# A change to a kernel

A Trainium2 kernel in raw Bass. Each change is traced through the code before it is run; then its result is given, and at the end why.

## The inputs

From the reference program:

~~~python
D_MODEL = 1024
BATCH = 1
SEQ = 256
DEPTH = 1
CHUNK = 64
Q_BLOCK = 128
EPS = 1e-6
FOX_HEADS = 4
FOX_DIM = 128
GDN_HEADS = 4
GDN_DK = 128
GDN_DV = 128
GDN_CONV = 4
SB_HEADS = 4
SB_DIM = 128
MEM_TOKENS = 256
MEM_HEADS = 4
MEM_DIM = 128
D_FF = 2816
FFN_CONV = 3
N_BRANCH = 3
FOX_W = FOX_HEADS * FOX_DIM
GDN_KW = GDN_HEADS * GDN_DK
GDN_VW = GDN_HEADS * GDN_DV
SB_W = SB_HEADS * SB_DIM
MEM_W = MEM_HEADS * MEM_DIM
IN_SPLITS = (
    FOX_W, FOX_W, FOX_W, FOX_HEADS,
    GDN_KW, GDN_KW, GDN_VW, GDN_HEADS, GDN_HEADS, GDN_VW,
    SB_W, SB_W, SB_W,
    N_BRANCH * D_MODEL,
)
N_IN = sum(IN_SPLITS)
RET_WIDTH = D_MODEL // 2
RET_HEADS = 4
RET_HEAD_DIM = RET_WIDTH // RET_HEADS
CONV_WIDTH = D_MODEL - RET_WIDTH
CONV_GROUPS = 8
CONV_K = 3
MIX_WIDTH = RET_WIDTH + CONV_WIDTH
IN_COLS = 4 * RET_WIDTH + 3 * CONV_WIDTH
CHUNK_2 = 128
ROPE_BASE = 10000.0
N_GROUPS = 8
EXPERTS_PER_GROUP = 8
N_EXPERTS = N_GROUPS * EXPERTS_PER_GROUP
TOP_K = 2
MOE_BLOCK = 128
def setup_inputs(seed=0):
    out = dict(first_inputs(seed))
    for name, value in second_inputs(seed + 1).items():
        if name != "x":
            out[name + "_2"] = value
    return out
def setup_inputs(seed=0):
    import zlib
    import numpy as np
    out = dict(_drawn_inputs(seed))
    spreads = {}
    factors = {'fox_qnorm': 5.192,
     'fox_knorm': 7.632,
     'gdn_onorm': 3.56,
     'gate_bias': 8.0,
     'norm_xq': 8.0,
     'norm_mem': 8.0,
     'mq_norm': 8.0,
     'mk_norm': 8.0,
     'ffn_conv_b': 4.565,
     'ret_gn_w_2': 5.577,
     'norm2_w_2': 3.207,
     'router_g_b_2': 8.0,
     'router_e_b_2': 8.0,
     'final_norm_w_2': 2.845}
    for name, (base, spread) in spreads.items():
        noise = np.random.default_rng([zlib.crc32(name.encode()), seed]).standard_normal(out[name].shape)
        drawn = base * np.exp(spread * noise) if base else spread * noise
        out[name] = __import__('jax').numpy.asarray(drawn.astype(out[name].dtype))
    for name, factor in factors.items():
        out[name] = (out[name] * factor).astype(out[name].dtype)
    return out
~~~

## The kernel

This version passes the check below. Parts that the changes do not touch are left out, as marked.

~~~python
from contextlib import ExitStack
import numpy as np
import concourse.bass as bass
from concourse import mybir
ALU = mybir.AluOpType
ACT = mybir.ActivationFunctionType
F32 = mybir.dt.float32
I32 = mybir.dt.int32
BF16 = mybir.dt.bfloat16
F32R = mybir.dt.float32r
AX = mybir.AxisListType.X
P = 128
T = 256
TT = T // P
D = 1024
DC = D // P
# ... lines 17 to 22 left out
GROUP = 4
NG = E // GROUP
MAXPASS = T // CAP
# ... lines 26 to 33 left out
def columns(*parts):
    at, n = {}, 0
    for name, width in parts:
        at[name] = slice(n, n + width)
        n += width
    return at, n
C1, NC1 = columns(("ident", P), ("ones", 256), ("inv1024", P), ("eps", 1), ("before", P), ("slots", CAP),
# ... lines 41 to 45 left out
SM, NSM = columns(("norm_mix", DC), ("norm_xq", DC), ("norm_mem", DC), ("norm_ffn", DC), ("norm1", DC),
                  ("norm2", DC), ("final", DC), ("fox_q", 1), ("fox_k", 1), ("gdn_o", 1), ("mq", 1), ("mk", 1),
                  ("ret_gn", H), ("gate_b", 3 * DC), ("gdn_conv", 48), ("ffn_conv", 6 * FC), ("ffn_b", 2 * FC),
                  ("conv2", 12), ("rows", 3))
UNITS = [f"{_w}{_u}" for _w in ("gq", "gk", "gv", "gz", "fq", "fk", "fv", "sq", "sk", "sv") for _u in range(2)]
for _b in "acb":
    UNITS += [f"g{_b}00", f"g{_b}01", f"o{_b}_0", f"g{_b}10", f"g{_b}11", f"o{_b}_1"]
UNITS += [f"{_w}{_u}" for _w in ("out0", "out1", "mk", "mq", "mv", "mo_") for _u in range(2)]
UNITS += ["U0", "U1"]
for _j in range(FC // 2):
# ... lines 56 to 62 stand in the diff
            if name not in sems:
                sems[name] = ctx.enter_context(nc.semaphore(name))
            return sems[name]
        WORDS = 57000
        arena_at = -(-nc.sbuf_base // 32) * 32
        arena = ctx.enter_context(nc.sbuf_tensor("arena", [P, WORDS], F32))
        psum = ctx.enter_context(nc.psum_tensor("psum", [P, 8, 512], F32))
        warm_out = ctx.enter_context(nc.sbuf_tensor("warm_out", [P, 16], F32))
        n_iter_i = ctx.enter_context(nc.sbuf_tensor("n_iter_i", [P, 1], I32))
        def half(v, w=T):
            return v.rearrange("p (a b) -> p a b", b=w)
        def placed(name, at, shape, dtype=F32):
            assert at + int(np.prod(shape)) <= WORDS, (name, at, shape)
            t = nc.alloc_sbuf_tensor_at(name, [P, *shape], dtype, offset=arena_at + 4 * at)
            return t[(slice(None),) * (1 + len(shape))]
        def rounded(name, at, *shape):
            return placed(name, at, shape, F32R)
        def carve(stage, at, *parts):
            tensors = {}
            for name, *shape in parts:
                tensors[name] = placed(f"{stage}_{name}", at, shape)
                at += int(np.prod(shape))
            return tensors, at
        A, FREE = carve("a", 0, ("gdn_qk", H, 2, T), ("gdn_v", H, T), ("kd", 2 * H, 2, P), ("k_in", 2 * H, P),
                        ("k_tail", 2 * H, P), ("eg", H, T))
        RING = FREE
        raw = carve("w", RING, ("raw", RAW, UNIT))[0]["raw"]
# ... lines 90 to 93 left out
        B, LATE = carve("all", RINGS_END, ("c1", NC1), ("sm", NSM), ("rb", 72), ("x", DC, T), ("h", DC, T), ("h_lo", DC, T),
                        ("sq", DC, T))
        c1, sm, rb, x, h, sq = (B[k] for k in ("c1", "sm", "rb", "x", "h", "sq"))
        H_AT = LATE - 3 * DC * T
        h_high, h_low = rounded("h_high", H_AT, DC, T), rounded("h_low", H_AT + DC * T, DC, T)
        AB, _ = carve("a", LATE, ("t", 2 * H, P), ("u", 2 * H, P), ("fox_q", H, T), ("fox_k", H, T), ("fox_v", TT, 512),
# ... lines 100 to 102 left out
        A["tmp"] = carve("a", _ - DC * ROWS_W, ("tmp", 512))[0]["tmp"]
        A["h"] = carve("a", LATE, ("h", DC, T))[0]["h"]
        A["lm"], A["xx"] = (half(sq[:, 4 * i:4 * i + 4, :].rearrange("p a b -> p (a b)"), P) for i in range(2))
        A["gsb"] = half(sq[:, 4:8, :].rearrange("p a b -> p (a b)"), 512)
        A["tmp2"] = carve("a", LATE, ("tmp2", 4, 512))[0]["tmp2"]
# ... lines 108 to 110 left out
        yb = rounded("yb_high", LATE + 9 * W4, H, T), rounded("yb_low", LATE + 8 * W4, H, T)
        A["mixed"] = carve("a", 0, ("mixed", DC, T))[0]["mixed"]
        mixed = rounded("mixed_high", 3 * W4, DC, T), rounded("mixed_low", 5 * W4, DC, T)
        M, _ = carve("m", LATE, ("mem", DC, T), ("hm_hi", DC, T), ("hm_lo", DC, T), ("q", H, T), ("k", H, T), ("v", TT, 512),
# ... lines 115 to 117 left out
        F, _ = carve("f", LATE + DC * T, ("y", 3, 2, T), ("sa", 3, T), ("act", 2, T), ("act_hi", 4, T), ("act_lo", 4, T),
# ... lines 119 to 122 left out
        R, _ = carve("r", LATE, ("cat", DC, T), ("q", H, T), ("k", H, T), ("kraw", H, T), ("v", TT, 512), ("qraw", H, T),
                     ("g", H, T), ("gb", H, T), ("gc", H, T), ("pt", 2, 384))
        R["c2"] = carve("r", 0, ("c2", NC2))[0]["c2"]
        cat = rounded("cat_high", LATE + 2 * W4, DC, T), rounded("cat_low", LATE + 4 * W4, DC, T)
        R_G = LATE + DC * T + 6 * W4
        R_END = -(-_ // 8) * 8
        r_gained = rounded("r_gained_high", R_G, DC, T), rounded("r_gained_low", R_END, DC, T)
        X, X_END = carve("x", LATE, ("lg", TT, 72), ("one_g", TT, 8), ("el", TT, E), ("r", TT, 64),
                     ("gate", TT, E), ("member", TT, E), ("rank", TT, E), ("htok", TT, D), ("s", TT, GROUP * CAP),
                     ("sg", TT, GROUP * P), ("xt", DC, P), ("sil", P), ("act", P), ("actT", P), ("yb", T),
                     ("scat", T), ("count", 80))
# ... lines 134 to 139 stand in the diff
            return c1[base:base + rows, s.start + lo:s.start + lo + n]
        def S_(name, i=0, base=0, rows=P):
            c = SM[name].start + i
            return sm[base:base + rows, c:c + 1]
        ident = C("ident")
        class Banks:
            def __init__(self, name, banks):
                self.banks, self.name, self.units = banks, name, {}
            def fill(self, pe, unit):
# ... lines 149 to 153 left out
                return psum[:, self.banks[b], :]
# ... lines 155 to 159 left out
            def wait(self, eng, unit):
                n = self.units[unit]
                eng.wait_ge(*self.full(unit))
                return psum[:, self.banks[n % len(self.banks)], :]
# ... lines 164 to 170 left out
        E_W, E_END = carve("e", 0, *((f"{nm}{b}", *shape) for b in range(2)
                                 for nm, shape in (("gu", (DC, 2, 512)), ("dn", (4, D)))))
        assert E_END == RINGS_END
        E_W["gu2"] = carve("e", X_END, ("gu2", DC, 2, 512))[0]["gu2"]
        E_W["dn2"] = carve("e", H_AT + DC * T, ("dn2", 4, D))[0]["dn2"]
        E_W["gu3_lo"] = carve("e", RINGS_END + C1_EARLY, ("gu3_lo", DC // 2, 2, 512))[0]["gu3_lo"]
        E_W["gu3_hi"] = carve("e", H_AT - DC * T, ("gu3_hi", DC // 2, 2, 512))[0]["gu3_hi"]
        E_W["dn3"] = carve("e", X_END + 2 * SLOT, ("dn3", 4, D))[0]["dn3"]
        expert_dn = [E_W[f"dn{j}"] for j in range(GROUP)]
# ... lines 180 to 196 left out
        NORMS = ("mix", "mem", "xq", "ffn", "n1", "n2", "final")
        def quarter(name, q):
            return 4 * NORMS.index(name) + q + 1
# ... lines 200 to 209 left out
        def _(pe):
# ... lines 211 to 218 left out
            def chunk_of(pair, *at):
                return [v[(slice(None), *at)] for v in pair]
            HI = (h_high, h_low)
            def split_input(name):
                return "input_low", lambda k: quarter(name, k // 2)
# ... lines 224 to 229 left out
            def unit(name, src=HI, ready=None, order=range(DC)):
                w, seen = parts(name, DC), [0]
                ps = half(proj.fill(pe, name))
                for i in range(2):
                    for k in order:
                        chunk_ready(ready, k, seen)
                        last = product(ps[:, i, :], chunk_of(w, k, slice(i * P, (i + 1) * P)), chunk_of(src, k, slice(None)),
# ... lines 237 to 239 left out
            def unit_tok(name, src=HI):
                w = parts(name, DC)
                ps = half(proj.fill(pe, name))
                for t in range(TT):
                    for k in range(DC):
                        last = product(ps[:, t, :], chunk_of(src, k, slice(t * P, (t + 1) * P)), chunk_of(w, k, slice(None)),
# ... lines 246 to 248 left out
            def unit_o(tile, u, src, ready):
# ... lines 250 to 252 left out
                for i in range(2):
                    n = 2 * (u % 2) + i
                    for k in range(H):
                        chunk_ready((ready, lambda k: k + 1) if u == 0 else None, k, seen)
                        last = product(ps[:, i, :], chunk_of(w, k, slice(n * P, (n + 1) * P)), chunk_of(src, k, slice(None)),
# ... lines 258 to 260 left out
            def mean_square(name, first=0, last=DC):
                ps = aux.fill(pe, f"ms_{name}") if first == 0 else psum[:, 4 + aux.units[f"ms_{name}"] % 4, :]
                for k in range(first, last):
                    pe.wait_ge(sem("squares"), quarter(name, k // 2))
                    ins = mm(ps[:, 0:T], C("inv1024"), sq[:, k, :], start=(k == 0), stop=(k == DC - 1))
                if last == DC:
                    aux.filled(ins, f"ms_{name}")
            def head_sums(name, ready, src, width, weights="inv128", heads=range(H)):
                for hd in heads:
                    ps = aux.fill(pe, f"{name}{hd}")
                    pe.wait_ge(sem(ready), hd + 1)
                    aux.filled(mm(ps[:, 0:width], C(weights, n=P), src(hd), start=True, stop=True), f"{name}{hd}")
# ... lines 273 to 288 left out
            for unit_name, rows_of in (("tok", ((0, 64), (1, 64))), ("tok_beta", ((2, 32),))):
                ps = aux.fill(pe, unit_name)
                for t in range(TT):
                    for j, (row, base) in enumerate(rows_of):
                        o = (len(rows_of) * t + j) * H
                        last = mm(ps[:, o:o + H], A["rows"][base:base + H, row, t * P:(t + 1) * P],
                                  ident[base:base + H, base:base + H], start=True, stop=True)
                aux.filled(last, unit_name)
            for q in range(2):
                ps = half(aux.fill(pe, f"decay{q}"))
                for i in range(2):
                    hd = 2 * q + i
                    last = mm(ps[:, i, :], C("sel", H, hd * 256, P, 64), A["rows"][64:64 + H, 0, :], start=True, stop=True)
# ... lines 302 to 306 left out
            for t in range(TT):
                for nm, src, ready in (("k", lambda hd: A["gdn_qk"][:, hd, 1, t * P:(t + 1) * P], "gdn_k"),
# ... lines 309 to 311 left out
                    for hd in range(H):
                        last = nc.tensor.transpose(ps[:, hd * P:(hd + 1) * P], src(hd), ident)
# ... lines 314 to 343 left out
            def pv(name, hd, ready, pt, v):
                ps = aux.fill(pe, f"{name}{hd}")
                pe.wait_ge(sem(ready), hd + 1)
                mm(ps[:, 0:T], v[:, 0, hd * P:(hd + 1) * P], pt[:, hd % 2, 0:T], start=True, stop=False,
                   skip_group_check=True)
                aux.filled(mm(ps[:, P:T], v[:, 1, hd * P:(hd + 1) * P], pt[:, hd % 2, T:384], start=False, stop=True,
                              skip_group_check=True), f"{name}{hd}")
# ... lines 351 to 360 left out
            def sb_sums(hd):
# ... lines 362 to 367 left out
                mm(ps[:, T:384], C("tri"), lk[:, T:384], start=False, stop=True,
                   skip_group_check=True).then_inc(sem("sb_sum"), 1)
# ... lines 370 to 459 left out
            def gate(b, hf, p):
                unit(f"g{b}{hf}{p}")
            def o_unit(b, hf, p, src, ready):
                unit_o(f"o{b}", 2 * hf + p, src, ready)
            def branch(b, src, ready, steps):
# ... lines 465 to 469 left out
                for hf in range(2):
                    for p in range(2):
                        gate(b, hf, p)
                        step()
                    for p in range(2):
                        o_unit(b, hf, p, src, ready)
# ... lines 476 to 486 left out
            branch("b", yb, "yb", [])
# ... lines 488 to 505 left out
            def mem_turn(hd):
                ps = aux.fill(pe, f"mpt{hd}")
                pe.wait_ge(sem("mem_p"), hd + 1)
                for kb in range(2):
                    for t in range(TT):
                        last = nc.tensor.transpose(ps[:, kb * T + t * P:kb * T + (t + 1) * P],
                                                   M["s"][:, hd % 2, t * T + kb * P:t * T + (kb + 1) * P], ident)
# ... lines 513 to 530 left out
            def up(c):
# ... lines 532 to 535 left out
                for g in range(2):
                    for k in range(DC):
                        chunk_ready(ready, k, seen)
                        last = product(ps[:, g, :], chunk_of(w, k, slice(g * P, (g + 1) * P)),
                                       chunk_of(f_gained if c < 2 else HI, k, slice(None)), k == 0, k == DC - 1)
# ... lines 541 to 547 left out
            def down(j):
                w = parts(f"D{j}", 2)
                ends = j == FC // 2 - 1
                steps = [(c, n) for c in range(2) for n in range(DC)]
                for c, n in sorted(steps, key=lambda step: step[1] // 2) if ends else steps:
                    if n == 0:
                        pe.wait_ge(sem("ffn_act"), 2 * j + c + 1)
                    last = product(down_ps[n // 2][:, n % 2, :], chunk_of(w, c, slice(n * P, (n + 1) * P)),
                                   chunk_of((act_high, act_low), (2 * j + c) % 4, slice(None)),
                                   j == 0 and c == 0 and n % 2 == 0, ends and c == 1, skip_group_check=True)
# ... lines 558 to 561 left out
                done[f"D{j}"] = aux.full("down3") if ends else (sem("ffn_act_used"), 2 * j + 2)
# ... lines 563 to 580 left out
            pe.wait_ge(sem("input_low"), quarter("n1", 3))
# ... lines 582 to 613 left out
                for t in range(TT):
                    mm(router_ps[t], h[:, k, t * P:(t + 1) * P], X["router_w"][:, k, :], start=(k == 0), stop=False)
            for t in range(TT):
                aux.filled(mm(router_ps[t], C("ones", 1, 0, P), rb[0:1, :], start=False, stop=True), f"router{t}")
            for t in range(TT):
                for hf in range(2):
                    ps = proj.fill(pe, f"htok{t}{hf}")
                    for i in range(4):
                        last = nc.tensor.transpose(ps[:, i * P:(i + 1) * P], h[:, 4 * hf + i, t * P:(t + 1) * P], ident)
# ... lines 623 to 630 stand in the diff
            ps = aux.fill(pe, "rank")
            mm(ps[:, 0:E], C("before"), X["member"][:, 0, :], start=True, stop=True)
            mm(ps[:, E:2 * E], C("ones", n=P), X["member"][:, 0, :], start=True, stop=False)
            mm(ps[:, E:2 * E], C("before"), X["member"][:, 1, :], start=False, stop=True)
            mm(ps[:, 2 * E:3 * E], C("ones", n=P), X["member"][:, 0, :], start=True, stop=False)
            aux.filled(mm(ps[:, 2 * E:3 * E], C("ones", n=P), X["member"][:, 1, :], start=False, stop=True), "rank")
            keep_x(2, 3)
            pe.wait_ge(sem("zeroed"), 1)
            pe.wait_ge(sem("ranked"), 1)
            pe.wait_ge(sem("n_iter"), 1)
            n_iter = pe.value_load(n_iter_i[0:1, 0:1], min_val=NG, max_val=NG * MAXPASS)
            def gate_up(i, j):
                pe.wait_ge(sem(f"gu_loaded{j}"), gu_landed(j, i))
                for k in range(DC):
                    for s in range(4):
                        last = mm(half(psum[32 * s:32 * s + 32, GU_BANK[j % 2], 0:256], P),
                                  X["xt"][:, k, CAP * j:CAP * (j + 1)],
                                  expert_gu(j, k)[:, :, s * P:(s + 1) * P], start=(k == 0), stop=(k == DC - 1))
                last.then_inc(sem("gate_up"), 1)
            with pe.Fori(0, n_iter) as i:
                pe.wait_ge(sem("placed"), i + 1)
                for c in range(DC):
                    for t in range(TT):
                        last = mm(psum[:, 4 + c // 4, (c % 4) * P:(c % 4 + 1) * P], X["htok"][:, t, c * P:(c + 1) * P],
# ... lines 655 to 660 left out
                gate_up(i, 0)
                gate_up(i, 1)
                for j in range(GROUP):
                    q = i * GROUP + (j + 1)
                    if j >= 2:
                        gate_up(i, j)
                    if j == 0:
                        pe.wait_ge(sem("places"), i + 1)
                    for t in range(TT):
                        last = nc.tensor.transpose(psum[:, 7, 256 + t * P:256 + (t + 1) * P],
                                                   X["sg"][:, t, j * P:(j + 1) * P], ident)
                    last.then_inc(sem("scatter"), 1)
                    pe.wait_ge(sem("e_act"), q)
                    nc.tensor.transpose(psum[:, GU_BANK[j % 2], 256:384], X["act"], ident).then_inc(sem("e_turned"), 1)
                    pe.wait_ge(sem("e_actT"), q)
                    pe.wait_ge(sem("scatter_kept"), q)
                    pe.wait_ge(sem(f"dn_loaded{j}"), (i + 1) * 16)
                    for c in range(4):
                        for s in range(4):
                            last = mm(psum[32 * s:32 * s + 32, 7, 0:256], X["actT"][:, CAP * c:CAP * (c + 1)],
# ... lines 681 to 699 stand in the diff
            ac = nc.scalar.activation
            def link(ins):
                chain[0] += 1
                ins.then_inc(sem("act_chain"), 1)
                act.wait_ge(sem("act_chain"), chain[0])
            warmed = [0]
            def warm(function):
                n = warmed[0]
                ac(warm_out[0:1, n:n + 1], c1[0:1, C1["eps"]], function)
                warmed[0] += 1
            def root(unit, out, n=T):
                ps = aux.wait(act, unit)[:, 0:n]
                ps = ps if n == T else half(ps)
                link(ac(out, ps, ACT.Sqrt, bias=C("eps")))
                aux.release(act, unit)
                act.sem_inc(sem("root_ready"), 1)
            def squares(name, src, ready):
                for q in range(DC // 2):
                    act.wait_ge(*ready(q))
                    ac(sq[:, 2 * q:2 * q + 2, :], src[:, 2 * q:2 * q + 2, :], ACT.Square).then_inc(sem("squares"), 1)
# ... lines 720 to 723 left out
            def gained_high(name, src, ready, gain, dst):
                for k in range(DC):
                    if k % 2 == 0:
                        act.wait_ge(*ready(k // 2))
                    ac(dst[:, k, :], src[:, k, :], ACT.Copy, scale=S_(gain, k)).then_inc(sem("gained_high"), 1)
# ... lines 729 to 738 left out
            squares("mix", x, lambda q: (sem("x_loaded"), 16))
            ahead(UNITS[0], 0)
            warm(ACT.Sqrt)
# ... lines 742 to 745 left out
            cv = lambda ch, tap: S_("gdn_conv", 4 * ch + tap)
            def conv_dst(ch):
                return A["gdn_qk"][:, ch % H, ch // H, :] if ch < 2 * H else A["gdn_v"][:, ch % H, :]
            for nm, first in (("gq", 0), ("gk", H), ("gv", 2 * H)):
                for u in range(2):
                    ps = half(proj.wait(act, f"{nm}{u}"))
                    for i in range(2):
                        ch = first + 2 * u + i
                        last = ac(conv_dst(ch), ps[:, i, :], ACT.Copy, scale=cv(ch, 3))
# ... lines 755 to 758 left out
            ac(rw[0:H, 4, :], ps[0:H, 0:T], ACT.Abs, bias=S_("rows", 0, 0, H))
            ac(rw[64:64 + H, 4, :], ps[64:64 + H, 0:T], ACT.Abs, bias=S_("rows", 2, 64, H))
            link(ac(rw[32:32 + H, 2, :], ps[32:32 + H, 0:T], ACT.Sigmoid))
            ac(rw[0:H, 4, :], rw[0:H, 4, :], ACT.Exp, scale=-1.0)
            ac(A["st"][64:64 + H, 30:31], S_("rows", 1, 64, H), ACT.Exp)
            link(ac(rw[64:64 + H, 4, :], rw[64:64 + H, 4, :], ACT.Exp, scale=-1.0))
            ac(rw[0:H, 5, :], rw[0:H, 4, :], ACT.Ln, bias=1.0)
            ac(rw[64:64 + H, 5, :], rw[64:64 + H, 4, :], ACT.Ln, bias=1.0).then_inc(sem("rows_ln"), 1)
# ... lines 767 to 772 left out
            for hd in range(H):
# ... lines 774 to 776 left out
                ac(sq[:, 2 * hd:2 * hd + 2, :], A["gdn_qk"][:, hd, :, :], ACT.Square).then_inc(sem("gdn_sq"), 1)
# ... lines 778 to 807 left out
            for hd in range(H):
                ac(sq[:, hd, :], A["fox_q"][:, hd, :], ACT.Square).then_inc(sem("fox_sq_q"), 1)
            for hd in range(H):
                ac(sq[:, H + hd, :], A["fox_k"][:, hd, :], ACT.Square).then_inc(sem("fox_sq_k"), 1)
# ... lines 812 to 819 left out
            def sb_evac(u):
# ... lines 821 to 824 left out
                else:
                    c = slice(2 * (u % 2), 2 * (u % 2) + 2)
                    link(ac(A["sb_q" if nm == "sq" else "sb_k"][:, c, :], ps, ACT.Copy, scale=SCALE if nm == "sq" else 1.0))
# ... lines 828 to 832 left out
            for t in range(TT):
                ps = aux.wait(act, f"turn_k{t}")
                for hd in range(H):
                    un = t * H + hd
                    ac(A["k_in"][:, un, :], ps[:, hd * P:(hd + 1) * P], ACT.Copy, scale=A["tok"][:, t, 16 + hd:17 + hd])
                    last = ac(A["k_tail"][:, un, :], ps[:, hd * P:(hd + 1) * P], ACT.Copy,
                              scale=A["tok"][:, t, 4 + hd:5 + hd])
                aux.emptied(last, f"turn_k{t}")
                ps = aux.wait(act, f"turn_v{t}")
                for hd in range(H):
                    un = t * H + hd
                    last = ac(A["v_in"][:, un, :], ps[:, hd * P:(hd + 1) * P], ACT.Copy,
                              scale=A["tok"][:, t, 8 + hd:9 + hd])
# ... lines 846 to 848 left out
            def solve_evac(lv, t):
                ps = aux.wait(act, f"x{lv}{t}")
                for hd in range(H):
                    un = t * H + hd
                    last = ac(A["xx"][:, un, :], ps[:, hd * P:(hd + 1) * P], ACT.Copy,
                              scale=A["tok"][:, t, 8 + hd:9 + hd])
# ... lines 855 to 857 left out
            def softmax_exp(buf, st, pre, hd, spans):
                act.wait_ge(sem(f"{pre}_max"), hd + 1)
                for t, (lo, n) in enumerate(spans):
                    last = ac(buf[:, hd % 2, lo:lo + n], buf[:, hd % 2, lo:lo + n], ACT.Exp,
                              bias=st[:, 8 * (hd % 2) + 2 + t:8 * (hd % 2) + 3 + t],
                              accum_out=st[:, 8 * (hd % 2) + 4 + t:8 * (hd % 2) + 5 + t])
# ... lines 864 to 895 left out
            def sb_log(hd):
# ... lines 897 to 904 left out
                ac(w, w, ACT.Ln, bias=1.0).then_inc(sem("sb_ln"), 1)
# ... lines 906 to 909 left out
            def gates(b, hf, p):
                if hf and not p:
                    ahead(f"o{b}_0")
                ps = half(proj.wait(act, f"g{b}{hf}{p}"))
# ... lines 914 to 916 left out
                for i in range(2):
                    br = "abc".index(b)
                    last = ac(A["gsb"][:, n % 2, i * T:(i + 1) * T], ps[:, i, :], ACT.Sigmoid,
                              bias=S_("gate_b", br * DC + hf * 4 + 2 * p + i))
# ... lines 921 to 934 left out
            for hd in range(H):
                ac(sq[:, hd, :], A["gdn_v"][:, hd, :], ACT.Square).then_inc(sem("gdn_osq"), 1)
# ... lines 937 to 945 left out
            squares("mem", M["mem"], lambda q: (sem("mem_loaded"), 16))
# ... lines 947 to 969 left out
            for u in range(2):
                ps = proj.wait(act, f"mq{u}")
                ac(M["sq_q"][:, 2 * u:2 * u + 2, :], half(ps), ACT.Square)
# ... lines 973 to 979 left out
            warm(ACT.Sqrt)
# ... lines 981 to 986 left out
            def mem_exp(hd):
# ... lines 988 to 990 left out
                for t in range(TT):
                    last = ac(M["s"][:, hd % 2, t * T:(t + 1) * T], ps[:, t, :], ACT.Exp, bias=st[:, 2 + t:3 + t],
                              accum_out=st[:, 4 + t:5 + t])
# ... lines 994 to 996 left out
            warm(ACT.Exp)
# ... lines 998 to 1008 left out
            squares("ffn", x, added(1))
            ahead("mo_1")
            warm(ACT.Sqrt)
# ... lines 1012 to 1015 left out
            def tap(c):
                if c >= 4 and c % 2 == 0:
                    ahead(f"D{c // 2 - 2}")
# ... lines 1019 to 1025 left out
                for g in range(2):
                    ch = g * FC + c
                    last = ac(F["y"][:, c % 3, g, :], ps[:, g, :], ACT.Identity, bias=S_("ffn_b", ch),
                              scale=S_("ffn_conv", 3 * ch + 2))
# ... lines 1030 to 1039 left out
            ahead(f"D{FC // 2 - 2}")
            act.wait_ge(sem("normed"), chunks("ffn"))
            gained_high("n1", x, added(2), "norm1", r_gained[0])
            squares("n1", x, added(2))
            ahead(f"D{FC // 2 - 1}")
# ... lines 1045 to 1051 left out
            warm(ACT.Sqrt)
# ... lines 1053 to 1084 left out
            for hd in range(H):
# ... lines 1086 to 1088 left out
                ac(sq[:, hd, :], R["qraw"][:, hd, :], ACT.Square).then_inc(sem("ret_d2"), 1)
            ahead("u21")
            for u in range(2):
                act.wait_ge(sem("conv_in"), u + 1)
                for i in range(2):
                    ch = 2 * u + i
                    last = ac(R["cat"][:, H + ch, :], R["gc"][:, ch, :], ACT.Copy, scale=S_("conv2", 3 * ch + 2))
# ... lines 1096 to 1112 left out
            squares("n2", x, added(3))
            warm(ACT.Sqrt)
            root("ms_n2", sq[:, 0, :])
            for t in range(TT):
                for hf in range(2):
                    ps = proj.wait(act, f"htok{t}{hf}")
                    ac(X["htok"][:, t, hf * 512:(hf + 1) * 512], ps, ACT.Copy).then_inc(sem("htok"), 1)
            warm(ACT.Exp)
            act.wait_ge(sem("group_max"), 1)
            for t in range(TT):
                last = ac(X["r"][:, t, 8:16], X["lg"][:, t, 0:8], ACT.Exp, bias=X["r"][:, t, 1:2],
                          accum_out=X["r"][:, t, 2:3])
# ... lines 1125 to 1127 left out
            warm(ACT.Silu)
            act.wait_ge(sem("n_iter"), 1)
            n_iter = act.value_load(n_iter_i[0:1, 0:1], min_val=NG, max_val=NG * MAXPASS)
            with act.Fori(0, n_iter) as i:
                act.wait_ge(sem("xt_lo"), i + 1)
                ac(X["xt"][:, 0:4, :], half(psum[:, 4, :], P), ACT.Copy).then_inc(sem("xt_lo_kept"), 1)
                for j in range(GROUP):
                    q = i * GROUP + (j + 1)
                    act.wait_ge(sem("gate_up"), q)
                    ac(X["sil"], psum[:, GU_BANK[j % 2], 0:P], ACT.Silu).then_inc(sem("e_silu"), 1)
                    act.wait_ge(sem("scatter"), q)
# ... lines 1139 to 1150 stand in the diff
            chain = [0]
            def link(ins):
                chain[0] += 1
                ins.then_inc(sem("dve_chain"), 1)
                dve.wait_ge(sem("dve_chain"), chain[0])
            roots = [0]
            def inverse_root(rs):
                roots[0] += 1
                dve.wait_ge(sem("root_ready"), roots[0])
                link(V.reciprocal(rs, rs))
            def normalise(name, src, dst, gain, parts=None):
                rs = sq[:, 0, :]
                inverse_root(rs)
                def low_part(q):
                    c = slice(2 * q, 2 * q + 2)
                    dve.wait_ge(sem("input_high"), quarter(name, q))
                    V.tensor_tensor(parts[1][:, c, :], dst[:, c, :], parts[0][:, c, :].bitcast(F32),
                                    ALU.subtract).then_inc(sem("input_low"), 1)
                for k in range(DC):
                    last = V.scalar_tensor_tensor(dst[:, k, :], src[:, k, :], S_(gain, k), rs, ALU.mult, ALU.mult)
# ... lines 1171 to 1179 left out
            def gained_low(name, src, gain, parts, k):
                dve.wait_ge(sem("gained_high"), gained(name, k))
                V.scalar_tensor_tensor(parts[1][:, k, :], src[:, k, :], S_(gain, k), parts[0][:, k, :].bitcast(F32),
# ... lines 1183 to 1202 left out
            V.tensor_scalar(A["st"][:, 24:25], S_("fox_q"), SCALE, None, ALU.mult)
# ... lines 1204 to 1206 left out
            for nm, first in (("gq", 0), ("gk", H), ("gv", 2 * H)):
                for u in range(2):
# ... lines 1209 to 1211 left out
                    for s in (1, 2, 3):
                        for i in range(2):
                            ch = first + 2 * u + i
                            o = conv_dst(ch)[:, s:T]
                            ins = V.scalar_tensor_tensor(o, ps[:, i, 0:T - s], S_("gdn_conv", 4 * ch + 3 - s), o,
# ... lines 1217 to 1228 left out
            V.tensor_scalar(rw[0:H, 4, :], ps[0:H, 0:T], S_("rows", 0, 0, H), 0.0, ALU.add, ALU.min)
            link(V.tensor_scalar(rw[64:64 + H, 4, :], ps[64:64 + H, 0:T], S_("rows", 2, 64, H), 0.0, ALU.add, ALU.max))
            V.tensor_tensor(rw[0:H, 4, :], rw[0:H, 4, :], rw[0:H, 5, :], ALU.subtract)
            link(V.tensor_tensor(rw[64:64 + H, 4, :], rw[64:64 + H, 4, :], rw[64:64 + H, 5, :], ALU.add))
            aux.emptied(V.tensor_tensor_scan(rw[0:H, 3, :], C("ones", H), rw[0:H, 4, :], 0.0, ALU.mult, ALU.add), "rows")
            link(V.tensor_scalar(rw[64:64 + H, 4, :], rw[64:64 + H, 4, :], A["st"][64:64 + H, 30:31], -1.0, ALU.mult, ALU.mult))
            dve.sem_inc(sem("fox_c"), 1)
            link(V.tensor_tensor_scan(rw[64:64 + H, 0, :], C("reset", H, base=64), rw[64:64 + H, 4, :], 0.0, ALU.mult, ALU.add))
            g4 = half(rw[64:64 + H, 0, :], CHUNK)
            V.tensor_tensor(half(rw[64:64 + H, 1, :], CHUNK),
                            g4[:, :, CHUNK - 1:CHUNK].broadcast_to([H, T // CHUNK, CHUNK]), g4,
                            ALU.subtract).then_inc(sem("gdn_tail"), 1)
            lows("fk1")
            for hd in range(H):
                rs = sq[:, 2 * hd:2 * hd + 2, :]
                inverse_root(rs)
# ... lines 1245 to 1259 left out
            for q in range(2):
                ps = half(aux.wait(dve, f"decay{q}"))
                dve.wait_ge(sem("gdn_eg"), q + 1)
                for i in range(2):
                    hd = 2 * q + i
                    for t in range(TT):
                        un = q * H + 2 * i + t
                        last = V.scalar_tensor_tensor(A["t"][:, un, :], ps[:, i, t * P:(t + 1) * P],
                                                      A["tok"][:, t, hd:hd + 1], C("chunk_mask"), ALU.subtract, ALU.add)
# ... lines 1269 to 1272 left out
            for nm, gain in (("q", A["st"][:, 24:25]), ("k", S_("fox_k"))):
                for hd in range(H):
                    rs = sq[:, (0 if nm == "q" else H) + hd, :]
                    inverse_root(rs)
# ... lines 1277 to 1279 left out
            for t in range(TT):
                for q in range(2):
# ... lines 1282 to 1284 left out
                    for i in range(2):
                        hd = 2 * q + i
                        dt = A["t"][:, 2 * hd + t, :].rearrange("p (a b) -> p a b", a=1).broadcast_to([P, 2, P])
# ... lines 1288 to 1292 left out
            def lm(lv):
                m = C("levels", lo=lv * P, n=P).rearrange("p (a b) -> p a b", a=1).broadcast_to([P, 2 * H, P])
                V.tensor_tensor(A["lm"], A["kd"][:, :, 1, :], m, ALU.mult).then_inc(sem("gdn_lm"), 1)
            def solve_sub(lv, t, nm):
                ps = half(aux.wait(dve, f"{nm}{lv}{t}"), P)
                o = A[nm][:, t * H:(t + 1) * H, :]
                src = ident.rearrange("p (a b) -> p a b", a=1).broadcast_to([P, H, P]) if lv == 0 else o
# ... lines 1300 to 1377 left out
            def sb_keep(hd):
# ... lines 1379 to 1382 left out
                V.tensor_tensor(s, s, C("sb_neg"), ALU.mult).then_inc(sem("sb_lk"), 1)
# ... lines 1384 to 1417 left out
            for hd in range(H):
# ... lines 1419 to 1425 left out
                split(yb[0][:, hd, :], yb[1][:, hd, :], o).then_inc(sem("yb"), 1)
# ... lines 1427 to 1582 left out
            for u in range(2):
                dve.wait_ge(sem("conv_tap"), u + 1)
                for s in (1, 2):
                    for i in range(2):
                        ch = 2 * u + i
                        o = R["cat"][:, H + ch, s:T]
                        last = V.scalar_tensor_tensor(o, R["gc"][:, ch, 0:T - s], S_("conv2", 3 * ch + 2 - s), o,
                                                      ALU.mult, ALU.add)
                    link(last)
            for hd in range(H):
                rs = sq[:, hd, :]
                inverse_root(rs)
                o = R["qraw"][:, hd, :]
                link(V.scalar_tensor_tensor(o, o, S_("ret_gn", hd), rs, ALU.mult, ALU.mult))
            lows("g21")
            for u in range(2):
                dve.wait_ge(sem("conv_gb"), u + 1)
                c = slice(H + 2 * u, H + 2 * u + 2)
# ... lines 1601 to 1625 left out
            def first_of_max(dst, src, top):
                for t in range(TT):
                    last = V.scalar_tensor_tensor(r[:, t, 16:24], src[:, t, :], r[:, t, top:top + 1], C("first", n=8),
# ... lines 1629 to 1635 left out
            for t in range(TT):
                oh = X["one_g"][:, t, :].rearrange("p (a b) -> p a b", b=1).broadcast_to([P, 8, 8])
# ... lines 1638 to 1651 left out
            for t in range(TT):
                oh = X["one_g"][:, t, :].rearrange("p (a b) -> p a b", b=1).broadcast_to([P, 8, 8])
                ee = r[:, t, 56:64].rearrange("p (a b) -> p a b", a=1).broadcast_to([P, 8, 8])
# ... lines 1655 to 1658 left out
            link(V.tensor_scalar(X["count"][:, 8:8 + MAXPASS - 1], C("steps"), X["count"][:, 0:1], float(NG),
# ... lines 1660 to 1662 left out
            V.tensor_copy(n_iter_i[:, :], X["count"][:, 1:2]).then_inc(sem("n_iter"), 1)
# ... lines 1664 to 1666 left out
            def places(g0):
                for t in range(TT):
                    rk = X["rank"][:, t, bass.ds(g0, GROUP)]
                    last = V.tensor_tensor(half(X["s"][:, t, :], CAP),
                                           C("slots").rearrange("p (a b) -> p a b", a=1).broadcast_to([P, GROUP, CAP]),
                                           rk.rearrange("p (a b) -> p a b", b=1).broadcast_to([P, GROUP, CAP]),
                                           ALU.is_equal)
                last.then_inc(sem("placed"), 1)
            def gated(g0):
                for t in range(TT):
                    gt = X["gate"][:, t, bass.ds(g0, GROUP)]
                    s = X["s"][:, t, :].rearrange("p (a r c) -> p a r c", a=GROUP, r=1).broadcast_to([P, GROUP, 4, CAP])
                    last = V.tensor_tensor(X["sg"][:, t, :].rearrange("p (a r c) -> p a r c", a=GROUP, r=4), s,
                                           gt.rearrange("p (a r c) -> p a r c", r=1, c=1).broadcast_to([P, GROUP, 4, CAP]),
                                           ALU.mult)
                    rk = X["rank"][:, t, bass.ds(g0, GROUP)]
# ... lines 1683 to 1698 left out
            for t in range(TT):
                oh = X["one_g"][:, t, :].rearrange("p (a b) -> p a b", b=1).broadcast_to([P, 8, 8])
                ee = r[:, t, 40:48].rearrange("p (a b) -> p a b", a=1).broadcast_to([P, 8, 8])
# ... lines 1702 to 1705 left out
            dve.wait_ge(sem("n_iter"), 1)
            n_iter = dve.value_load(n_iter_i[0:1, 0:1], min_val=NG, max_val=NG * MAXPASS)
            with dve.Fori(0, n_iter) as i:
                dve.wait_ge(sem("xt_hi"), i + 1)
                V.tensor_copy(X["xt"][:, 4:8, :], half(psum[:, 5, :], P)).then_inc(sem("xt_hi_kept"), 1)
                for j in range(GROUP):
                    q = i * GROUP + (j + 1)
                    dve.wait_ge(sem("e_silu"), q)
                    V.tensor_tensor(X["act"], X["sil"], psum[:, GU_BANK[j % 2], P:2 * P], ALU.mult).then_inc(sem("e_act"), 1)
                    dve.wait_ge(sem("down"), q)
                    V.tensor_copy(X["yb"], psum[:, 7, 0:256]).then_inc(sem("e_y"), 1)
                g0 = ((i + 1) % NG) * GROUP
                dve.wait_ge(sem("places"), i + 1)
                places(g0)
# ... lines 1720 to 1729 stand in the diff
            sp.dma_start(c1[:, 0:C1_EARLY], c1_in[:, 0:C1_EARLY]).then_inc(sem("consts_loaded"), 16)
            sp.dma_start(sm, sm_in).then_inc(sem("consts_loaded"), 16)
            for n, name in enumerate(UNITS):
                if n >= RAW:
                    sp.wait_ge(*done[UNITS[n - RAW]])
                if n == 3:
                    sp.dma_start(A["rows_w"], rows_w_in).then_inc(sem("rows_w_loaded"), 16)
                    sp.dma_start(c1[:, C1_EARLY:], c1_in[:, C1_EARLY:]).then_inc(sem("late_consts_loaded"), 16)
                    sp.dma_start(rb[0:1, :], rb_in).then_inc(sem("rb_loaded"), 16)
                if name == "mk0":
                    sp.wait_ge(sem("mixed"), 4)
                    sp.dma_start(M["mem"], mem_in).then_inc(sem("mem_loaded"), 16)
                if name == "U4":
                    sp.wait_ge(*added(0)(3))
                    sp.dma_start(R["c2"], c2_in).then_inc(sem("c2_loaded"), 16)
                    sp.dma_start(X["router_w"], router_w_in).then_inc(sem("router_w_loaded"), 16)
                sp.dma_start(raw[:, place(name), :], dense_in[n]).then_inc(loaded(name)[0], 16)
            def load_part(e, at, n, dst, landed):
                sp.dma_start(dst, experts_in[bass.ds(e, 1), :, at:at + n].rearrange("a p w -> p (a w)")
# ... lines 1749 to 1755 left out
            sp.wait_ge(sem("ret_p"), H)
            load_gate_up(0, 0)
            sp.wait_ge(sem("cat"), 2 * H)
            load_gate_up(2, 2)
            load_gate_up3(3, "gu3_lo")
            sp.wait_ge(*done[UNITS[LAST - RAW + 2]])
            load_down(0, 0)
            sp.wait_ge(*done[UNITS[LAST]])
            load_gate_up(1, 1)
            load_down(1, 1)
            sp.wait_ge(sem("normed"), chunks("n2"))
            load_down(2, 2)
            sp.wait_ge(sem("x_kept"), 4)
            load_down(3, 3)
            load_gate_up3(3, "gu3_hi")
            sp.wait_ge(sem("n_iter"), 1)
            n_iter = sp.value_load(n_iter_i[0:1, 0:1], min_val=NG, max_val=NG * MAXPASS)
            with sp.Fori(1, n_iter) as i:
                for j in range(GROUP):
                    e = sp.snap((i % NG) * GROUP + j)
                    used = i * GROUP + (j - 3)
                    sp.wait_ge(sem("gate_up"), used)
                    if j < 3:
                        load_gate_up(e, j)
                    else:
                        load_gate_up3(e, "gu3_lo")
# ... lines 1782 to 1790 stand in the diff
    c1 = np.zeros((P, NC1), np.float32)
    def put(c, at, name, v):
        c[:, at[name]] = v
    put(c1, C1, "ident", np.eye(P))
    put(c1, C1, "ones", 1.0)
    put(c1, C1, "inv128", 1.0 / P)
    put(c1, C1, "inv1024", 1.0 / D)
    put(c1, C1, "tri", i[:, None] >= i[None, :])
# ... lines 1799 to 1809 left out
    for s in LEVELS:
        lv.append((i[:, None] // (2 * s) == i[None, :] // (2 * s)) & (i[:, None] // s % 2 == 0) & (i[None, :] // s % 2 == 1))
# ... lines 1812 to 1819 left out
    put(c1, C1, "eps", EPS)
    c2 = np.zeros((P, NC2), np.float32)
    hf = P // 2
    rot = np.zeros((P, P))
    rot[i[:hf] + hf, i[:hf]] = -1.0
    rot[i[:hf], i[:hf] + hf] = 1.0
    put(c2, C2, "rot", rot)
    inv = (np.float32(10000.0) ** (-np.arange(hf, dtype=np.float32) / np.float32(hf))).astype(np.float32)
    ang = (np.arange(T, dtype=np.float32)[None, :] * inv[:, None]).astype(np.float32)
# ... lines 1829 to 1833 left out
    for hd in range(H):
        lg = np.log1p(-(2.0 ** (-5.0 - hd)))
        rel = (i[None, :] - i[:, None]).astype(np.float64)
# ... lines 1837 to 1841 left out
def kernel(**inputs):
# ... lines 1843 to 1846 left out
    def chunks(v):
        return np.ascontiguousarray(v.reshape(-1, P).T)
    def tile(w):
        return w.reshape(-1, P, w.shape[1]).transpose(1, 0, 2)
# ... lines 1851 to 1854 left out
    for name, key in (("norm_mix", "norm_mix"), ("norm_xq", "norm_xq"), ("norm_mem", "norm_mem"), ("norm_ffn", "norm_ffn"),
                      ("norm1", "norm1_w_2"), ("norm2", "norm2_w_2"), ("final", "final_norm_w_2"), ("fox_q", "fox_qnorm"),
                      ("fox_k", "fox_knorm"), ("gdn_o", "gdn_onorm"), ("mq", "mq_norm"), ("mk", "mk_norm"),
                      ("ret_gn", "ret_gn_w_2"), ("gate_b", "gate_bias"), ("ffn_b", "ffn_conv_b")):
        put(name, chunks(a[key].reshape(-1)))
    for name, key in (("gdn_conv", "gdn_conv"), ("ffn_conv", "ffn_conv"), ("conv2", "conv_w_2")):
        w = a[key][0]
        put(name, w.reshape(w.shape[0], -1, P).transpose(2, 1, 0).reshape(P, -1))
# ... lines 1863 to 1877 left out
    def lay(name, w):
        dense[ORDER[name]] = tile(w).reshape(P, UNIT)
# ... lines 1880 to 1884 left out
    for bn, b in enumerate("abc"):
        for hf in range(2):
            lay_all(f"g{b}{hf}", col["gate"][:, bn * D + hf * 512:bn * D + (hf + 1) * 512], 256)
        lay_all(f"o{b}_", a[f"w_o{b}"][0], 512)
    for hf in range(2):
        lay_all(f"out{hf}", a["w_out"][0][:, hf * 512:(hf + 1) * 512], 256)
        lay_all(f"o2{hf}", wo2[:, hf * 512:(hf + 1) * 512], 256)
    lay_all("mk", a["w_mkv"][0][:, 0:512], 256)
    lay_all("mv", a["w_mkv"][0][:, 512:1024], 256)
    lay_all("mq", a["w_mq"][0], 256)
    lay_all("mo_", a["w_mo"][0], 512)
    up, dn = a["w_up"][0], a["w_down"][0]
    for c in range(FC):
        lay(f"U{c}", np.concatenate([up[:, c * P:(c + 1) * P], up[:, (FC + c) * P:(FC + c + 1) * P]], 1))
    for j in range(FC // 2):
        lay(f"D{j}", dn[j * 256:(j + 1) * 256])
    for j, name in enumerate(("q2", "k2", "v2", "g2", "gb2", "gc2", "u2")):
        lay_all(name, win2[:, j * 512:(j + 1) * 512], 256)
# ... lines 1903 to 1908 stand in the diff
    ev[:, :, 0] = gub[:, :, 0:4].reshape(E, P, SLOT)
    ev[:, :, 1] = gub[:, :, 4:8].reshape(E, P, SLOT)
    ev[:, :, 2] = a["w_down_2"][0].reshape(E, 4, P, D).transpose(0, 2, 1, 3).reshape(E, P, SLOT)
    del gub
    def features(v):
        return np.ascontiguousarray(v[0].T.reshape(DC, P, T).transpose(1, 0, 2))
    nc = bacc.Bacc("TRN2", target_bir_lowering=False, num_devices=1, dynamic_dma_scratch_size=1024)
# ... lines 1916 to 1926 stand in the diff
~~~

## The check

Each version is built for the chip and then run in the instruction-level simulator with its race detector on. The run must end, and the outputs must be finite and agree with the reference within bounds. A version can fail by a data race, a semaphore race, a deadlock, NaN or inf, wrong values, a read of memory that it has not written, or a refusal by the build. The simulator fills memory that was never written with NaN and refuses most reads of bytes that still belong to an earlier tile. The race detector takes semaphore waits and drains, with what follows from them, as order. Queue order serves between TensorE's matmuls and transposes, except in the row-tile case below; on another engine it does not order a compute instruction's write after an earlier compute instruction's read, whatever the distance. It also counts as data races, when nothing orders them, two engines on one PSUM bank and 32-partition quadrant, reads included; two matmuls from different row tiles of one tiling mode into one bank and quadrant; and two Pool instructions in which different Q7 cores both read or both write the same 16 partitions, the cores being counted from each operand's start partition. A wait on an engine's compute instruction covers its earlier compute instructions. Most reads of SBUF or PSUM bytes last written under another tensor's name are refused, padding included.

## Change 1, to the kernel above

~~~diff
--- before.py
+++ after.py
@@ -56,7 +56,7 @@
     UNITS += [f"U{_c}" for _c in (2 * _j + 2, 2 * _j + 3) if _c < FC] + [f"D{_j}"]
 UNITS += [f"{_w}{_u}" for _w in ("q2", "k2", "v2", "gc2", "u2", "gb2", "g2", "o20", "o21") for _u in range(2)]
 ORDER = {name: n for n, name in enumerate(UNITS)}
-def program(nc, c1_in, c2_in, sm_in, rb_in, x_in, mem_in, dense_in, rows_w_in, router_w_in, experts_in, out):
+def program(nc, c1_in, c2_in, sm_in, rb_in, x_in, mem_in, dense_in, rows_w_in, router_w_in, final_w_in, experts_in, out):
     with ExitStack() as ctx:
         sems = {}
         def sem(name):
@@ -134,6 +134,10 @@
         X["zero"] = placed("x_zero", X_END, (P,), BF16)
         X_END += P // 2
         X["router_w"] = carve("x", X_END + 2 * SLOT, ("router_w", DC, 72))[0]["router_w"]
+        tok_w = carve("y", 0, ("w", D))[0]["w"]
+        tok_sq = carve("y", H_AT + 2 * DC * T, ("sq", 4, T))[0]["sq"]
+        tok_out = carve("y", H_AT, ("out", TT, D))[0]["out"]
+        tok_st = X["r"].rearrange("p a b -> p (a b)")
         def C(name, rows=P, lo=0, n=None, base=0):
             s = C1[name]
             n = s.stop - s.start if n is None else n
@@ -623,8 +627,12 @@
                     proj.filled(last, f"htok{t}{hf}")
             def keep_x(*banks):
                 for b in banks:
-                    mm(psum[:, b, :], ident, x[:, 2 * b:2 * b + 2, :].rearrange("p a b -> p (a b)"), start=True, stop=False,
-                       skip_group_check=True).then_inc(sem("x_kept"), 1)
+                    for t in range(TT):
+                        for i in range(2):
+                            o = t * T + i * P
+                            last = mm(psum[:, b, o:o + P], x[:, 2 * b + i, t * P:(t + 1) * P], ident, start=(o == 0),
+                                      stop=False, skip_group_check=True)
+                    last.then_inc(sem("x_kept"), 1)
             pe.wait_ge(sem("htok"), 4)
             keep_x(0, 1)
             pe.wait_ge(sem("member"), 1)
@@ -681,19 +689,14 @@
                                       expert_dn[j][:, c, s * T:(s + 1) * T], start=(c == 0), stop=(c == 3))
                     last.then_inc(sem("down"), 1)
                     pe.wait_ge(sem("e_y"), q)
-                    for d in range(2):
+                    for t in range(TT):
                         for s in range(4):
-                            last = mm(psum[:, s, d * T:(d + 1) * T], X["yb"][32 * s:32 * s + 32, d * P:(d + 1) * P],
-                                      X["scat"][32 * s:32 * s + 32, :], start=False, stop=False, skip_group_check=True)
+                            last = mm(psum[:, s, t * T:(t + 1) * T], X["scat"][32 * s:32 * s + 32, t * P:(t + 1) * P],
+                                      X["yb"][32 * s:32 * s + 32, :], start=False, stop=False, skip_group_check=True)
             for b in range(4):
                 last = mm(psum[:, b, 0:2], X["zero"][:, 0:P], X["zero"][:, 0:2], start=False, stop=True,
                           skip_group_check=True)
             last.then_inc(sem("moe_done"), 1)
-            ps = psum[:, 4, :]
-            for k in range(DC):
-                pe.wait_ge(sem("squares"), quarter("final", k // 2))
-                last = mm(ps[:, 0:T], C("inv1024"), sq[:, k, :], start=(k == 0), stop=(k == DC - 1))
-            last.then_inc(sem("ms_final"), 1)
         @block.scalar
         def _(act):
             chain = [0]
@@ -1139,12 +1142,11 @@
                     ac(X["scat"], psum[:, 7, 256:512], ACT.Copy).then_inc(sem("scatter_kept"), 1)
                     act.wait_ge(sem("e_turned"), q)
                     ac(X["actT"], psum[:, GU_BANK[j % 2], 256:384], ACT.Copy).then_inc(sem("e_actT"), 1)
+            warm(ACT.Sqrt)
             act.wait_ge(sem("moe_done"), 1)
-            for q in range(DC // 2):
-                ac(sq[:, 2 * q:2 * q + 2, :], half(psum[:, q, :]), ACT.Square).then_inc(sem("squares"), 1)
-            warm(ACT.Sqrt)
-            act.wait_ge(sem("ms_final"), 1)
-            ac(sq[:, 0, :], psum[:, 4, 0:T], ACT.Sqrt, bias=C("eps")).then_inc(sem("root_ready"), 1)
+            for t in range(TT):
+                link(ac(tok_sq, psum[:, 0:4, t * T:(t + 1) * T], ACT.Square, accum_out=tok_st[:, t:t + 1]))
+                ac(tok_st[:, 4 + t:5 + t], tok_st[:, t:t + 1], ACT.Sqrt, scale=1.0 / D, bias=C("eps")).then_inc(sem("root_ready"), 1)
         @block.vector
         def _(dve):
             V = nc.vector
@@ -1720,10 +1722,14 @@
                 dve.wait_ge(sem("placed"), i + 2)
                 gated(g0)
             dve.wait_ge(sem("moe_done"), 1)
-            inverse_root(sq[:, 0, :])
-            for k in range(DC):
-                V.scalar_tensor_tensor(h[:, k, :], half(psum[:, k // 2, :])[:, k % 2, :], S_("final", k), sq[:, 0, :], ALU.mult,
-                                       ALU.mult).then_inc(sem("result"), 1)
+            dve.wait_ge(sem("final_w_loaded"), 16)
+            for t in range(TT):
+                inverse_root(tok_st[:, 4 + t:5 + t])
+                for hf in range(2):
+                    c = slice(hf * 512, (hf + 1) * 512)
+                    V.scalar_tensor_tensor(half(tok_out[:, t, c]), psum[:, 2 * hf:2 * hf + 2, t * T:(t + 1) * T],
+                                           tok_st[:, 4 + t:5 + t], half(tok_w[:, c]), ALU.mult, ALU.mult).then_inc(
+                                               sem("result"), 1)
         @block.sync
         def _(sp):
             sp.dma_start(x, x_in).then_inc(sem("x_loaded"), 16)
@@ -1782,9 +1788,12 @@
                         load_gate_up3(e, "gu3_hi")
                     sp.wait_ge(sem("down"), used)
                     load_down(e, j)
+            sp.wait_ge(sem("gate_up"), n_iter * GROUP)
+            sp.dma_start(tok_w, final_w_in).then_inc(sem("final_w_loaded"), 16)
             for q in range(4):
-                sp.wait_ge(sem("result"), 2 * (q + 1))
-                sp.dma_start(out[:, 2 * q:2 * q + 2, :], h[:, 2 * q:2 * q + 2, :]).then_inc(sem("stored"), 16)
+                sp.wait_ge(sem("result"), q + 1)
+                o = (slice(None), q // 2, slice(q % 2 * 512, (q % 2 + 1) * 512))
+                sp.dma_start(out[o], tok_out[o]).then_inc(sem("stored"), 16)
             sp.wait_ge(sem("stored"), 64)
 def constants():
     i = np.arange(P)
@@ -1903,6 +1912,7 @@
     router_w = np.ascontiguousarray(tile(np.concatenate(
         [a["router_g_w_2"][0], a["router_e_w_2"][0].transpose(1, 0, 2).reshape(D, E)], 1)))
     rb = np.ascontiguousarray(np.concatenate([a["router_g_b_2"][0], a["router_e_b_2"][0].reshape(-1)])[None, :])
+    final_w = np.ascontiguousarray(np.broadcast_to(a["final_norm_w_2"].reshape(1, D), (P, D)).astype(f32))
     experts = np.empty((E, P, 3 * SLOT), f32)
     ev = experts.reshape(E, P, 3, SLOT)
     gub = np.stack([a["w_gate_2"][0], a["w_up_2"][0]], 2).reshape(E, DC, P, 1024).transpose(0, 2, 1, 3)
@@ -1916,11 +1926,11 @@
     arrays, args = {}, []
     for name, v in (("c1", c1), ("c2", c2), ("small", sm), ("router_b", rb), ("x_t", features(a["x"])),
                     ("mem_t", features(a["mem"])), ("dense", dense), ("rows_w", rows_w), ("router_w", router_w),
-                    ("experts", experts)):
+                    ("final_w", final_w), ("experts", experts)):
         arrays[name] = v
         args.append(nc.dram_tensor(name, v.shape, mybir.dt.from_np(v.dtype), kind="ExternalInput").ap())
-    args.append(nc.dram_tensor("out_t", (P, DC, T), F32, kind="ExternalOutput").ap())
+    args.append(nc.dram_tensor("out_t", (P, TT, D), F32, kind="ExternalOutput").ap())
     program(nc, *args)
     r = run_bass_kernel_spmd(nc, [arrays], core_ids=[0])
     got = r.results[0]["out_t"]
-    return np.ascontiguousarray(got.transpose(1, 0, 2).reshape(D, T).T)[None]
+    return np.ascontiguousarray(got.transpose(1, 0, 2).reshape(T, D))[None]
~~~

### Trace

1. The hunks in order.
- `program` gains `final_w_in`.
- New names: `tok_w` at word 0 (1024 words), `tok_sq` at `H_AT + 2*DC*T` (4×256), `tok_out` at `H_AT` (2×1024), `tok_st` a [P,128] view of `X["r"]`.
- `keep_x`: four matmuls per bank (0 to 3), x stationary, `ident` moving; one `x_kept` increment per bank.
- Scatter matmuls: `scat` stationary, `yb` moving, output `psum[:, s, t*T:(t+1)*T]`.
- The PE mean-square block on bank 4 goes, with its `squares` waits and `ms_final`.
- ScalarE tail: `warm` moves up; per t a Square over banks 0:4 with `accum_out`, then a Sqrt that increments `root_ready`.
- VectorE tail: wait on `final_w_loaded`; per t `inverse_root`, then two `scalar_tensor_tensor` reading banks 0:2 and 2:4; `result` reaches 4.
- Sync tail: load of `tok_w` after `gate_up`; four stores, each after `result` q+1.
- Host: `final_w`, output shape (P, TT, D), final reshape.

2. `keep_x` layout. `mm(ps, lhsT, rhs)` gives `lhsT.T @ rhs`, so `x[:, 2b+i, tP:(t+1)P]` against `ident` puts tokens on partitions and the features of chunk 2b+i on columns. For b=0 the offsets o are 0, 128, 256, 384. Column `t*256 + i*128 + f` of bank b holds feature `256b + 128i + f` of token tile t. Does `start=(o == 0)` spoil later pieces? The Trainium skill, "PSUM — Partial Sum Buffer", states that a first matmul clears the written bits of the whole bank on the quadrants it writes, and that later matmuls overwrite where the bit is clear. All 128 partitions are written, so o=128, 256, 384 overwrite and set their bits. All 512 columns end up set, and the expert matmuls accumulate. `x_kept` still counts 1, 2, 3, 4, which matches `sp.wait_ge(sem("x_kept"), 4)`.

3. Scatter layout. `yb[32s:32s+32, :]` is the down product against `expert_dn[j][:, c, s*T:(s+1)*T]`, so it holds slots by features 256s to 256s+255. `scat[32s:32s+32, tP:(t+1)P]` holds slots by tokens of tile t, from the transposes into `psum[:, 7, 256 + t*P:...]`. The product is tokens by features 256s onward, landing in bank s, columns t*256 onward, as in step 2. Row tile s writes bank s only, so no two row tiles meet in one bank. Both operands start at partition 32s. The unchanged waits `scatter_kept` q and `e_y` q precede these reads.

4. Addresses. `H_AT = LATE - 3*DC*T` with `h`, `h_lo`, `sq` last in the carve, so `tok_out` lies on `h` (2048 words) and `tok_sq` on the first half of `sq`. `dn2` sits at `H_AT + DC*T` with 4096 words, covering `h_lo` and `sq`. Does the Square write `tok_sq` while expert 2's down matmul still reads `dn2`? `act.wait_ge(sem("moe_done"), 1)` stands before it, and `moe_done` is raised by a matmul after the loop, which covers the earlier PE reads. `tok_sq` is only written, never read. `tok_out` is written under its own name before the stores read it; the PE readers of `h` precede `moe_done`, which VectorE waits on.

5. `tok_w` at word 0 overlays `gu0`, the first tensor of `carve("e", 0, ...)`. Its last reader is `gate_up(n_iter-1, 0)`. `gate_up` rises four per trip, to `n_iter*4` at the last, which is the wait before the DMA. The last load into `gu0` was awaited by that matmul through `gu_loaded0`. `dn0` starts at word 8192, beyond the 1024 words. The read is held by `final_w_loaded` 16 from a single DMA. This overlay is ordered on both sides.

6. `tok_st` columns 0, 1, 4, 5 are `r[:, 0, 0:2]` and `r[:, 0, 4:6]`, under the same tensor name. The router's uses of `r` feed `gate` and `sg`; the PE waits on `places`, and `moe_done` follows. The lines tying those together are partly left out, so the chain is not confirmed in full. The Square is linked before the Sqrt reads its sum. `root_ready` gains two increments and `inverse_root` is called twice: with R earlier roots, the waits are R+1 and R+2, each on its own Sqrt. `link` inside `inverse_root` orders the reciprocal before its use as a pointer scalar. `squares` stops at 24 and nothing printed waits for `quarter("final", ...)` any more.

7. Operand legality. The Square reads a [128, 4, 256] PSUM pattern whose second dimension steps one bank within the partition. The VectorE instruction has one PSUM tensor input, [128, 2, 256], an SBUF scalar and an SBUF second input of equal shape. Values: hf=0 pairs banks 0, 1 with `tok_w[:, 0:512]`, hf=1 banks 2, 3 with 512:1024. Store q=0 waits for `result` 1 and takes t=0, 0:512; q=3 waits for 4 and takes t=1, 512:1024. The host's transpose gives token `t*128 + p`. The values are consistent.

8. The removed `ms_final` chain. Before, ScalarE finished all four Squares on banks 0 to 3, the PE waited on them, the single Sqrt followed, and only then VectorE read those banks. Now the order is:
- ScalarE: Square t=0 (banks 0 to 3, columns 0:256), link, Sqrt t=0 raising `root_ready` to R+1, Square t=1 (banks 0 to 3, columns 256:512), link, Sqrt t=1 raising R+2.
- VectorE: wait R+1, reciprocal, read banks 0 and 1 columns 0:256, read banks 2 and 3 columns 0:256, wait R+2.

Is Square t=1 ordered against VectorE's t=0 reads? VectorE's wait for R+1 covers ScalarE up to Sqrt t=0 only; Square t=1 comes after it. ScalarE has no wait on `result` or `dve_chain` between Sqrt t=0 and Square t=1; its only wait in the loop is on its own `act_chain`. Both instructions span all 128 partitions of banks 0 to 3. The columns are disjoint and both are reads, but the check counts two engines on one bank and quadrant as a race, reads included. The same skill page reports a ScalarE read against a VectorE read of disjoint columns of one bank as a collision, with wrong data returned. This pair is unordered on every schedule. It also overlaps in time: Square t=1 handles 1024 elements per partition right after Sqrt t=0, while VectorE starts after one short reciprocal.

9. VectorE's t=1 reads come after R+2, which covers both Squares, so only the t=0 pair conflicts. No wait is left without its increments: `final_w_loaded` 16, `result` 4 and `stored` 64 are all reached.

10. Weighing. Layouts, overlays and counts in steps 2 to 7 hold on the printed lines, and no refusal or deadlock was found ahead of the tail. The fault of step 8 is certain: ScalarE's second Square and VectorE's first two `scalar_tensor_tensor` share PSUM banks 0 to 3 with no order between them. The forecast is a data race of the PSUM bank kind.

Verdict before the run: it fails with a data race (chance of passing: 5 in 100).

### Result

The version failed with a data race.

~~~text
PsumBankConflict: PSUM bank conflict (core 0): DVE READ(psum) and the earlier Activation READ(psum) both use PSUM bank 0, partitions 0-31, and nothing orders them: the earlier instruction is Activation instruction #740 and engine DVE is only synchronized with Activation instructions through #739.
Prior Instruction I-7918 : ACT Activation out=[dt.float32@y_sq_160_set:[[1024, 128], [1, 1024]], dt.float32@x_r_143_set+1:[[128, 128], [1, 1]]] in=[dt.float32@psum_set+256:[[4096, 128], [512, 4], [1, 256]], 0, 1, 0] func=ActivationFunctionType.Square  update:S[act_chain]++1
Current Instruction I-9794 : DVE TensorScalarPtr wait:S[dve_chain]>=351 out=[dt.float32@y_out_161_set:[[2048, 128], [1, 512]]] in=[dt.float32@psum_set:[[4096, 128], [512, 2], [1, 256]], dt.float32@x_r_143_set+4:[[128, 128], [1, 1]], dt.float32@y_w_159_set:[[1024, 128], [1, 512]]] op0=AluOpType.mult reverse0=False op1=AluOpType.mult reverse1=False apply_transpose=False is_tensor_scalar_addr=False is_scalar_tensor_tensor=True is_tensor_tensor_scan=False negate_second_output=False  update:S[result]++1
~~~

## Trying a fix

Step 8 found it. Activation #740 is the Square with `psum_set+256` (t=1); #739, the t=0 Sqrt, is as far as DVE's `root_ready` wait reaches. The repair must put both Squares ahead of the first `root_ready` increment, which adds no semaphore.

~~~diff
--- before.py
+++ after.py
@@ -1147,4 +1147,5 @@
             for t in range(TT):
                 link(ac(tok_sq, psum[:, 0:4, t * T:(t + 1) * T], ACT.Square, accum_out=tok_st[:, t:t + 1]))
+            for t in range(TT):
                 ac(tok_st[:, 4 + t:5 + t], tok_st[:, t:t + 1], ACT.Sqrt, scale=1.0 / D, bias=C("eps")).then_inc(sem("root_ready"), 1)
         @block.vector
~~~

Each Square is linked before either Sqrt, so the first `root_ready` increment covers both PSUM reads, and ScalarE touches no bank afterwards. The sums keep separate columns 0 and 1, and both semaphore totals stay as they were. The later Sqrt writes column 5 while VectorE uses column 4. The remaining risk is a fault hidden behind the first, in the overlaid `tok_out`, the stores or the values; the printed waits order those. Chance of passing: 90 in 100.

The patched version passed the check.

The run confirms that ordering both Squares ahead of the first `root_ready` increment clears the reported conflict; the patched version was not run on a chip. The patch cures the fault and gives up any overlap of VectorE's t=0 reads with Square t=1. The cause's "must put both Squares ahead" is too strong: `act.wait_ge(sem("result"), 2)` before Square t=1 would also order the pair.

## Why change 1 failed

The deciding rule comes from the check and agrees with the Trainium skill, "PSUM — Partial Sum Buffer": two engines may not use one bank and quadrant at once, even as readers of disjoint columns. In the earlier kernel the single Sqrt came after all four Squares, through `ms_final`, so VectorE's wait covered every ScalarE read.

A chip would be harmed where the two engines read the same bank and quadrant at the same time: that page reports a collision error and mostly wrong data for the readers. Reads that overlap in time but stand in different banks at each moment do not collide.

The trace in hindsight. Step 8 decided it and named the pair that the message reports. Its "Both instructions span all 128 partitions of banks 0 to 3" holds for the Square alone: each VectorE instruction reads two of those banks, and the t=0 pair of them covers all four.

Step 4 missed an overlay: `gu3_hi` spans 4096 words from `H_AT - DC * T`, so `tok_out` lies on its second half; `moe_done` covers those PE readers too. Step 5's reader of `gu0`, and step 6's chain for `r` and count of 24, rested in part on left-out lines. Step 8's overlap in time is an estimate, which no run measured.

The patched version keeps the layouts of steps 2, 3 and 7, the `tok_w` and `tok_out` overlays and the `tok_st` columns of step 6, which settles them for the simulator only.

To carry over. When a layout change puts several tiles into the columns of the same PSUM banks and two engines are pipelined tile by tile, check that waits, on either engine, order each read or write of a bank and quadrant by one engine against each by the other. Disjoint columns and read-only access do not separate two engines on one bank and quadrant.
